# A change to a kernel

A Trainium2 kernel in Tile. Each change is traced through the code before it is run; then its result is given, and at the end why.

## The inputs

From the reference program:

~~~python
D_MODEL = 1024
BATCH = 1
SEQ = 256
DEPTH = 2
MIX_WIDTH = D_MODEL
MLA_HEADS = 8
MLA_V = (MIX_WIDTH // 2) // MLA_HEADS
MLA_NOPE = 64
MLA_ROPE = 32
MLA_Q_LORA = D_MODEL // 4
MLA_KV_LORA = D_MODEL // 8
FOX_HEADS = 8
FOX_HEAD_DIM = (MIX_WIDTH // 2) // FOX_HEADS
FOX_W = FOX_HEADS * FOX_HEAD_DIM
IN_SPLITS = (MLA_Q_LORA, MLA_KV_LORA, MLA_ROPE, FOX_W, FOX_W, FOX_W, FOX_HEADS)
IN_COLS = sum(IN_SPLITS)
Q_BLOCK = 128
ROPE_THETA = 10000.0
D_FF = D_MODEL * 7 // 2
N_EXPERTS = 8
TOP_K = 2
EPS = 1e-6
kernel_name = "hybrid_mla_fox_adaln_moe_trunk"
_drawn_inputs = setup_inputs
def setup_inputs(seed: int = 0) -> dict:
    key = jax.random.key(seed)
    ks = jax.random.split(key, 24)
    L, LD, LM = DEPTH, (DEPTH + 1) // 2, DEPTH // 2
    D, F, E = D_MODEL, D_FF, N_EXPERTS
    def nrm(k, shape, scale):
        return jax.random.normal(k, shape, jnp.float32) * scale
    def gain(k, shape):
        return 1.0 + 0.05 * jax.random.normal(k, shape, jnp.float32)
    positions = (jnp.arange(SEQ, dtype=jnp.int32)[None, :]
                 + jax.random.randint(ks[2], (BATCH, 1), 0, 1024, dtype=jnp.int32))
    return {
        "x": nrm(ks[0], (BATCH, SEQ, D), 1.0),
        "c": nrm(ks[1], (BATCH, D), 1.0),
        "positions": positions,
        "ada_w": nrm(ks[3], (L, D, 6 * D), 0.5 * D ** -0.5),
        "ada_b": nrm(ks[4], (L, 6 * D), 0.02),
        "attn_norm_g": gain(ks[5], (L, D)),
        "w_in": nrm(ks[6], (L, D, IN_COLS), D ** -0.5),
        "q_norm_g": gain(ks[7], (L, MLA_Q_LORA)),
        "w_uq": nrm(ks[8], (L, MLA_Q_LORA, MLA_HEADS * (MLA_NOPE + MLA_ROPE)), MLA_Q_LORA ** -0.5),
        "kv_norm_g": gain(ks[9], (L, MLA_KV_LORA)),
        "w_ukv": nrm(ks[10], (L, MLA_KV_LORA, MLA_HEADS * (MLA_NOPE + MLA_V)), MLA_KV_LORA ** -0.5),
        "fox_forget_b": jax.random.uniform(ks[11], (L, FOX_HEADS), jnp.float32, 1.0, 4.0),
        "mla_out_g": gain(ks[12], (L, MLA_HEADS * MLA_V)),
        "fox_out_g": gain(ks[13], (L, FOX_W)),
        "w_o": nrm(ks[14], (L, MIX_WIDTH, D), MIX_WIDTH ** -0.5),
        "ffn_norm_g": gain(ks[15], (L, D)),
        "dense_w_gate": nrm(ks[16], (LD, D, F), D ** -0.5),
        "dense_w_up": nrm(ks[17], (LD, D, F), D ** -0.5),
        "dense_w_down": nrm(ks[18], (LD, F, D), F ** -0.5),
        "router_w": nrm(ks[19], (LM, D, E), D ** -0.5),
        "moe_w_gate": nrm(ks[20], (LM, E, D, F), D ** -0.5),
        "moe_w_up": nrm(ks[21], (LM, E, D, F), D ** -0.5),
        "moe_w_down": nrm(ks[22], (LM, E, F, D), F ** -0.5),
        "final_norm_g": gain(ks[23], (D,)),
    }
def setup_inputs(seed=0):
    import zlib
    import numpy as np
    out = dict(_drawn_inputs(seed))
    spreads = {}
    factors = {'q_norm_g': 5.492, 'mla_out_g': 2.803, 'fox_out_g': 3.305}
    for name, (base, spread) in spreads.items():
        noise = np.random.default_rng([zlib.crc32(name.encode()), seed]).standard_normal(out[name].shape)
        drawn = base * np.exp(spread * noise) if base else spread * noise
        out[name] = __import__('jax').numpy.asarray(drawn.astype(out[name].dtype))
    for name, factor in factors.items():
        out[name] = (out[name] * factor).astype(out[name].dtype)
    return out
~~~

## The kernel

This version passes the check below. Parts that the changes do not touch are left out, as marked.

~~~python
import math
from collections import deque
from contextlib import ExitStack
from functools import partial
import numpy as np
import concourse.bass as bass
import concourse.tile as tile
from concourse import mybir
from concourse.bass import ds
from concourse._compat import with_exitstack
F32 = mybir.dt.float32
F32R = mybir.dt.float32r
BF16 = mybir.dt.bfloat16
I32 = mybir.dt.int32
U32 = mybir.dt.uint32
AF = mybir.ActivationFunctionType
ALU = mybir.AluOpType
AX = mybir.AxisListType
P = 128
D = 1024
KD = D // P
S = 256
NB = S // P
H = 8
HD = 64
ROPE = 32
FF = 3584
NF = FF // P
E = 8
CH = 4
FC = FF // CH
NFC = FC // P
DEPTH = 2
EPS = 1e-6
MLA_SCALE = 96.0 ** -0.5
FOX_SCALE = 0.125
NEG = -1.0e30
CAP = P
V_ADAB, V_ATTN, V_FFN, V_QN, V_KVN, V_OUT, V_FB = 0, 48, 56, 64, 66, 67, 75
V_LAYER = 76
C_ID, C_FREQ, C_PHASE, C_SIGN, C_TRI, C_ONES, C_MASK, C_IOTA = 0, 128, 129, 130, 132, 260, 388, 644
C_ALL = 772
RAW = 2048
RAW_BUFS = 8
SPLIT = 1024
GATES = (2, 5)
FIRST = (0, 0)
HELD = ((1, 5),)
SPLIT_BUFS = 4
MORE_BUFS = 5
LAST = 3
AHEAD = (1, 2)
TWO_PI = 2.0 * math.pi
ROUND = 12582912.0
PI_IN = 3.1415925
def _two_pi_parts():
    a = np.float32(6.28125)
    b = np.float32(np.floor((TWO_PI - float(a)) * 2.0 ** 21) / 2.0 ** 21)
    c = np.float32(TWO_PI - float(a) - float(b))
    return float(a), float(b), float(c)
class Stream:
    def __init__(self, nc, sources, pieces, raw_pool, split_pool, fold):
        self.nc, self.sources, self.pieces = nc, sources, pieces
        self.raw_pool, self.split_pool, self.fold = raw_pool, split_pool, fold
        self.left = [0] * len(sources)
        for u, *_ in pieces:
            self.left[u] += 1
        self.raw, self.pool_of, self.bufs = {}, {}, RAW_BUFS
        self.loaded = self.oldest = self.next_prep = 0
        self.prepped = self.given = self.released = 0
        self.ready, self.late, self.late_by = [], [], 6
        self.turns = [(split_pool, "whi", "wlo", SPLIT_BUFS)] * SPLIT_BUFS
        self.halves, self.held = [], {}
    def extend(self, raws, splits):
        for i in range(MORE_BUFS):
            self.pool_of[self.loaded + i] = raws
        self.bufs += MORE_BUFS
        self.turns.append(splits)
        self.load()
    def load(self, most=None):
        while self.oldest < len(self.sources) and not self.left[self.oldest]:
            self.raw.pop(self.oldest)
            self.oldest += 1
        while self.loaded < min(self.oldest + (most or self.bufs), len(self.sources)):
            src, n = self.sources[self.loaded]
            pool = self.pool_of.setdefault(self.loaded, self.pool_of.get(self.loaded - self.bufs,
                                                                          self.raw_pool))
            t = pool.tile([P, RAW], F32, tag="raw", name=f"raw{self.loaded}")
            self.nc.sync.dma_start(t[:, :n], src)
            self.raw[self.loaded] = t
            self.loaded += 1
    def prep(self, lazy=False):
# ... lines 93 to 104 left out
        else:
            self.turns.append(self.turns.pop(0))
            pool, *tags, bufs = self.turns[-1]
            hi, lo = (pool.tile([P, SPLIT], F32R, tag=tag, name=f"w{i}", bufs=bufs) for tag in tags)
# ... lines 109 to 113 left out
            self.prepped += 1
    def rest(self, n=None):
        n = len(self.ready) if n is None else n
        while len(self.ready) - len(self.halves) < n:
            u, raw, hi, lo = self.halves.pop(0)
            self.nc.vector.tensor_sub(lo, raw, hi.bitcast(F32))
            self.used(u)
    def used(self, u):
        self.left[u] -= 1
        self.load()
    def pump(self, most=None, need=0, lazy=False):
        n = 0
        while self.next_prep < len(self.pieces) and (most is None or n < most):
            if self.pieces[self.next_prep][3] is None:
                ahead = len(self.turns) - (self.prepped >= self.given + need)
                if self.prepped >= self.released + ahead:
                    break
            self.prep(lazy)
            n += 1
    def idle(self, most):
        self.released = self.given
        self.pump(most)
        self.settle()
    def settle(self, every=False):
        left = []
        for item in self.late:
            if every or item[1] <= 0:
                for put in item[0]() or ():
                    put()
            else:
                item[1] -= 1
                left.append(item)
        self.late = left
    def get(self, n=1):
        self.settle()
        self.released = self.given
        self.pump(need=n)
        self.rest(n)
        self.given += n
        got, self.ready = self.ready[:n], self.ready[n:]
        assert len(got) == n
        return got if n > 1 else got[0]
@with_exitstack
def trunk_kernel(ctx: ExitStack, tc: tile.TileContext, x, c, positions, w_early, w_moe, router_w,
                 vecs, ada_b, final_g, consts, out):
    nc = tc.nc
    keep = ctx.enter_context(tc.tile_pool(name="keep", bufs=1))
    raw_pool = ctx.enter_context(tc.tile_pool(name="raws", bufs=RAW_BUFS))
    split_pool = ctx.enter_context(tc.tile_pool(name="splits", bufs=SPLIT_BUFS))
    tiny = ctx.enter_context(tc.tile_pool(name="tiny", bufs=2))
    row_pool = ctx.enter_context(tc.tile_pool(name="rowp", bufs=1))
    acc_pool = ctx.enter_context(tc.tile_pool(name="accs", bufs=1))
    gate_end = ctx.enter_context(ExitStack())
    gate_pool = gate_end.enter_context(tc.tile_pool(name="gate", bufs=1))
    psum = ctx.enter_context(tc.tile_pool(name="psum", bufs=1, space=bass.MemoryType.PSUM))
    ctx.enter_context(tc.manual_schedule())
    def scratch(shape, dtype, name):
        return tiny.tile(shape, dtype, tag="w2", name=name, bufs=4)
    def bank(tag, shape, name):
        return psum.tile(shape, F32, tag=tag, name=name, bufs={"A": 4, "B": 2, "C": 2}[tag])
    c_sb = keep.tile([P, KD], F32, name="c_sb")
    c_line = acc_pool.tile([1, D], F32, tag="acc", name="c_line")
    cn = keep.tile([P, C_ALL], F32, name="cn")
    vc = keep.tile([P, DEPTH * V_LAYER], F32, name="vc")
    x_sb = keep.tile([P, NB, D], F32, name="x_sb")
    rw = keep.tile([P, KD * E + P - E], F32, name="rw")
    pos_i = keep.tile([P, S], I32, name="pos_i")
    mod = [keep.tile([P, 48], F32, name=f"mod{l}") for l in range(DEPTH)]
    rope_t = keep.tile([P, S], F32, name="rope_t")
    eps = keep.tile([P, 1], F32, name="eps")
    one = keep.tile([P, 1], F32, name="one")
    nc.sync.dma_start(c_sb, c)
    nc.sync.dma_start(c_line, bass.AP(tensor=c.tensor, offset=c.offset, ap=[[0, 1], [1, D]]))
    nc.sync.dma_start(pos_i[64:P], bass.AP(tensor=positions.tensor, offset=positions.offset,
                                           ap=[[0, 64], [1, S]]))
    nc.sync.dma_start(cn[:, :C_TRI], consts[:, :C_TRI])
    nc.gpsimd.memset(rw[:, KD * E:], 0.0)
    nc.vector.memset(eps, EPS)
    nc.vector.memset(one, 1.0)
    ident = cn[:, C_ID:C_ID + P]
    tri = cn[:, C_TRI:C_TRI + P]
    ones = cn[:, C_ONES:C_ONES + P]
    mask = cn[:, C_MASK:C_MASK + 2 * P]
    iota = cn[:, C_IOTA:C_IOTA + P]
    def vec(l, at, n):
        return vc[:, l * V_LAYER + at:l * V_LAYER + at + n]
    rows = {}
    def row(src, name, pool, at=0, n=D):
        t = pool.tile([P, n], F32, name=name)
        nc.gpsimd.dma_start(t, bass.AP(tensor=src.tensor, offset=src.offset + at, ap=[[0, P], [1, n]]))
        return t
    c_act = keep.tile([P, KD], F32, name="c_act")
    nc.scalar.activation(c_act, c_sb, AF.Silu)
    nc.scalar.activation(c_line, c_line, AF.Silu)
    fold_bank = ["B"]
    accs = {}
    def fold(w, l, section, k):
        if (l, section) == FIRST:
            for i in range(KD):
                nc.tensor.matmul(first_ps[:, k:k + P], w[:, i * P:(i + 1) * P], c_wide[:, i], start=(i == 0),
                                 stop=(i == KD - 1))
            nc.vector.tensor_add(mod[0][:, section * KD + k:section * KD + k + 1], first_ps[:, k:k + 1],
                                 vec(0, V_ADAB + section * KD + k, 1))
            return None
        if section not in GATES:
            nc.vector.tensor_tensor_reduce(out=w, in0=w, in1=c_row, scale=1.0,
                                           scalar=vec(l, V_ADAB + section * KD + k, 1), op0=ALU.mult,
                                           op1=ALU.add, accum_out=mod[l][:, section * KD + k:section * KD + k + 1])
            return None
        if k == 0:
            accs[l, section] = acc_pool.tile([P, D], F32, name="acc")
            nc.vector.tensor_scalar(accs[l, section], w, c_act[:, k:k + 1], None, ALU.mult)
        else:
            acc = accs[l, section]
            nc.vector.scalar_tensor_tensor(acc, w, c_act[:, k:k + 1], acc, ALU.mult, ALU.add)
        if k < KD - 1:
            return None
        def done():
            def add(hf, ps):
                g = rows[l, section][:, hf * 512:hf * 512 + 512]
                nc.vector.tensor_add(g, g, ps)
            adds = []
            for hf in range(2):
                ps = bank(fold_bank[0], [P, 512], "ps_fold")
                nc.tensor.matmul(ps, ones, accs[l, section][:, hf * 512:hf * 512 + 512], start=True, stop=True)
                adds.append(partial(add, hf, ps))
            return adds
        return done
    sources, pieces = [], []
    def unit(src, parts):
        n = sum(size_of(y) for y in parts)
        sources.append((bass.AP(tensor=src[0].tensor, offset=src[0].offset + src[1], ap=[[n, P], [1, n]]), n))
        o = 0
        for y in parts:
            place[y] = (len(sources) - 1, o)
            o += size_of(y)
        return P * n
    place = {}
    order = early_order()
    at = 0
    for parts in early_units():
        at += unit((w_early, at), parts)
    at = {}
# ... lines 257 to 268 left out
    ws = Stream(nc, sources, pieces, raw_pool, split_pool, fold)
    def mm3(out_, lh, ll, rh, rl, start, stop):
        nc.tensor.matmul(out_, lh, rh, start=start, stop=False)
        nc.tensor.matmul(out_, lh, rl, start=False, stop=False)
        nc.tensor.matmul(out_, ll, rh, start=False, stop=stop)
    def square_sum(src, dst):
        j = scratch([P, 512], BF16, "junk")
        nc.scalar.activation(j, src, AF.Square, accum_out=dst)
    def row_r(ss, n, name, between=None):
        r = tiny.tile([P, 1], F32, name="r_" + name, bufs=4)
        part = eps
        for i in range(ss.shape[1] - 1):
            m = tiny.tile([P, 1], F32, name="rs_m", bufs=4)
            nc.vector.scalar_tensor_tensor(m, ss[:, i:i + 1], 1.0 / n, part, ALU.mult, ALU.add)
            part = m
        if between:
            between()
        nc.scalar.activation(r, ss[:, -1:], AF.Ln, scale=1.0 / n, bias=part)
        nc.scalar.activation(r, r, AF.Exp, scale=-0.5)
        return r
    def row_diag(ss, n, name, between=None):
        r = row_r(ss, n, name, between)
        dg = tiny.tile([P, P], F32, name="diag", bufs=4)
        nc.vector.tensor_scalar(dg, ident, r, None, ALU.mult)
        return r, dg
    def turned(src, b, dg, ps):
        for kk in range(len(ps)):
            for j in range(2):
                k = 2 * kk + j
                nc.tensor.matmul(ps[kk][:, j, b * P:(b + 1) * P], src[:, b, k * P:(k + 1) * P], dg,
                                 start=True, stop=True)
    def turned_x():
        ps = [bank(tag, [P, 2, S], "ps_nt") for tag in "CCBB"]
        for b in range(NB):
            ss = tiny.tile([P, 2], F32, name="ss", bufs=4)
            for hf in range(2):
                square_sum(x_sb[:, b, hf * 512:hf * 512 + 512], ss[:, hf:hf + 1])
            turned(x_sb, b, row_diag(ss, D, "x")[1], ps)
        return ps
    def scale_of(l, at_g, section, pool, name):
        a = pool.tile([P, KD], F32, name=name)
        nc.vector.scalar_tensor_tensor(a, mod[l][:, section * 8:section * 8 + 8], 1.0,
                                       vec(l, at_g, KD), ALU.add, ALU.mult)
        return a
    def split(hi, lo, src):
        nc.scalar.activation(hi, src, AF.Copy)
        nc.vector.tensor_sub(lo, src, hi.bitcast(F32))
    def modulated_T(l, at_g, sc, sh, ps, put, ready=None):
        ws.rest()
        n = len(ps)
        def made(kk, a, by_act):
            hf = scratch([P, 2, S], F32, "hf")
            for j in range(2):
                k = 2 * kk + j
                shift = mod[l][:, sh * KD + k:sh * KD + k + 1]
                if by_act:
                    nc.scalar.activation(hf[:, j], ps[kk][:, j], AF.Identity, scale=a[:, k:k + 1], bias=shift)
                else:
                    nc.vector.tensor_scalar(hf[:, j], ps[kk][:, j], a[:, k:k + 1], shift, ALU.mult, ALU.add)
            return hf
        if ready:
            a = tiny.tile([P, KD], F32, name="a_col")
            for kk in range(n):
                ready(kk)
                k = 2 * kk
                nc.vector.scalar_tensor_tensor(a[:, k:k + 2], mod[l][:, sc * KD + k:sc * KD + k + 2], 1.0,
                                               vec(l, at_g + k, 2), ALU.add, ALU.mult)
                put(kk, made(kk, a, True))
            return
        a = scale_of(l, at_g, sc, tiny, "a_col")
        hf = [made(kk, a, kk % 2) for kk in range(2)]
        for kk in range(n):
            if kk + 2 < n:
                hf.append(made(kk + 2, a, kk % 2))
            put(kk, hf[kk])
    def split_T(hi, lo):
        return lambda kk, hf: split(hi[:, 2 * kk:2 * kk + 2], lo[:, 2 * kk:2 * kk + 2], hf)
    def close(l, section, acc, parts, n, table=None):
        ps = [bank(tag, [P, 2, S], "ps_nt") for tag in "BBCC"]
        ss = [tiny.tile([P, 2], F32, name="ss", bufs=4) for _ in range(NB)]
        rs = []
        for b in range(NB):
            for hf in range(2):
                for i in range(n):
                    parts(i, b, hf)
                c = slice(hf * 512, hf * 512 + 512)
                t = scratch([P, 512], F32, "gated")
                nc.vector.tensor_mul(t, acc[b][hf], rows[l, section][:, c])
                nc.vector.tensor_add(x_sb[:, b, c], x_sb[:, b, c], t)
                square_sum(x_sb[:, b, c], ss[b][:, hf:hf + 1])
            rs.append(row_diag(ss[b], D, "x", ws.rest if b else None))
        if table:
            nc.scalar.preload_act_table_set(table)
        turned(x_sb, 0, rs[0][1], ps)
        turned(x_sb, 1, rs[1][1], ps)
        return ps, [r for r, _ in rs]
    def rope_table():
        ang = scratch([P, S], F32, "ang")
        kf = scratch([P, S], F32, "kf")
        h = slice(64, P)
        nc.vector.tensor_copy(ang[h], pos_i[h])
        nc.vector.tensor_scalar(ang[h], ang[h], cn[h, C_FREQ:C_FREQ + 1], None, ALU.mult)
        nc.vector.tensor_scalar(kf[h], ang[h], 1.0 / TWO_PI, ROUND, ALU.mult, ALU.add)
        nc.vector.tensor_scalar(kf[h], kf[h], -ROUND, None, ALU.add)
        for part in _two_pi_parts():
            nc.vector.scalar_tensor_tensor(ang[h], kf[h], -part, ang[h], ALU.mult, ALU.add)
        nc.vector.tensor_scalar(ang[h], ang[h], cn[h, C_PHASE:C_PHASE + 1], None, ALU.add)
        nc.vector.tensor_scalar(kf[h], ang[h], math.pi, -TWO_PI, ALU.is_gt, ALU.mult)
        nc.vector.tensor_add(ang[h], ang[h], kf[h])
        nc.vector.tensor_scalar(ang[h], ang[h], -PI_IN, PI_IN, ALU.max, ALU.min)
        nc.scalar.activation(rope_t[h], ang[h], AF.Sin, scale=cn[h, C_SIGN:C_SIGN + 1])
    def column_products(hT_hi, hT_lo, ps):
        hi, lo = (x.rearrange("p (k m) -> p k m", k=KD) for x in ws.get())
        for k in range(KD):
            mm3(ps, hi[:, k], lo[:, k], hT_hi[:, k], hT_lo[:, k], k == 0, k == KD - 1)
    def mixer(l, pool, ps_x, loads=None, ready=None):
        hT_hi = pool.tile([P, KD, S], F32R, tag="hi8", name="hT_hi")
        hT_lo = pool.tile([P, KD, S], F32R, tag="lo8", name="hT_lo")
        modulated_T(l, V_ATTN, 1, 0, ps_x, split_T(hT_hi, hT_lo), ready)
        def project(ps):
            column_products(hT_hi, hT_lo, ps)
            after()
        aside = []
        def after():
            ws.idle(2)
            for steps in aside:
                next(steps, None)
        ps_q = bank("A", [P, 2, S], "ps_q")
        ps_k = bank("A", [P, S], "ps_k")
        ps_g = bank("C", [P, S], "ps_g")
        low = [ps_q[:, 0], ps_k, ps_q[:, 1]]
        sq = pool.tile([P, 3, S], F32, tag="sq", name="sq", bufs=1)
        fq = pool.tile([P, H, S], F32, tag="q", name="fq")
        fk = pool.tile([P, H, S], F32, tag="k", name="fk")
        nc.gpsimd.memset(fq[64:96], 1.0)
        nc.gpsimd.memset(fk[64:96], 0.0)
        nc.gpsimd.dma_start(fk[65:66], cn[0:16, C_ONES:C_ONES + P])
        rot = pool.tile([P, S], F32, name="rot")
        cq_hi = pool.tile([P, 3, S], F32R, name="cq_hi")
        cq_lo = pool.tile([P, 3, S], F32R, name="cq_lo")
        def forget():
            def head_rows(name):
                return pool.tile([P, 3 * P], F32, tag="pr", name=name, bufs=3)[0:8, 0:S]
            z, az = head_rows("fz"), head_rows("faz")
            nc.vector.tensor_scalar(z, ps_g[0:8], vec(l, V_FB, 1)[0:8], None, ALU.add)
            nc.vector.scalar_tensor_tensor(az, z, -1.0, z, ALU.mult, ALU.max)
            nc.vector.tensor_mul(rot[64:P], ps_g[64:P], rope_t[64:P])
            yield
            nc.scalar.activation(az, az, AF.Exp, scale=-1.0)
            nc.scalar.activation(az, az, AF.Ln, bias=one[0:8])
            nc.vector.tensor_add(rot[64:96], rot[64:96], rot[96:P])
            yield
            nc.vector.scalar_tensor_tensor(z, z, 0.0, az, ALU.min, ALU.subtract)
            cum = head_rows("fcum")
            nc.vector.tensor_tensor_scan(cum, ones[0:8, 0:1].to_broadcast([8, S]), z, 0.0, ALU.mult, ALU.add)
            yield
            fp, fn = head_rows("fp"), head_rows("fn")
            nc.vector.tensor_scalar(fp, cum, 1.0 / FOX_SCALE, None, ALU.mult)
            nc.vector.tensor_scalar(fn, cum, -1.0 / FOX_SCALE, None, ALU.mult)
            nc.gpsimd.dma_start(fq[65:66], fp)
            nc.gpsimd.dma_start(fk[64:65], fn)
        def norm_low_rank():
            yield
            ps_m = bank("B", [P, 2, S], "ps_m")
            for m in range(2):
                nc.tensor.matmul(ps_m[:, 0], ones, sq[:, m], start=(m == 0), stop=(m == 1))
            nc.tensor.matmul(ps_m[:, 1], ones, sq[:, 2], start=True, stop=True)
            yield
            r = pool.tile([P, 2, S], F32, name="r_lr")
            for m, n in enumerate((256, 128)):
                nc.scalar.activation(r[:, m], ps_m[:, m], AF.Ln, scale=1.0 / n, bias=eps)
            nc.scalar.activation(r, r, AF.Exp, scale=-0.5)
            yield
            cf = pool.tile([P, 3, S], F32, tag="sq", name="cf", bufs=1)
            for m in range(3):
                nc.vector.scalar_tensor_tensor(cf[:, m], low[m],
                                               vec(l, V_QN + m, 1), r[:, m // 2], ALU.mult, ALU.mult)
            yield
            split(cq_hi, cq_lo, cf)
        project(ps_g)
        aside.append(forget())
        for m in range(3):
            project(low[m])
            nc.scalar.activation(sq[:, m], low[m], AF.Square)
        aside.append(norm_low_rank())
        for dst in (fq, fk):
            for g in range(2):
                ps = bank("A", [P, 2, S], "ps_f")
                for m in range(2):
                    project(ps[:, m])
                nc.vector.tensor_copy(dst[0:64, 4 * g:4 * g + 4:2], ps[0:64])
                nc.scalar.activation(dst[0:64, 4 * g + 1:4 * g + 4:2], ps[64:P], AF.Copy)
        q, k = None, None
        sums = pool.tile([P, 2, NB, H], F32, name="sums")
        heads = [(1, h) for h in range(H)] + [(0, h) for h in range(H)]
        prob, probT, o_ps = {}, {}, {}
        def score(g, h):
            qt, kt, n, sc = (fq, fk, 96, FOX_SCALE) if g else (q, k, 96, MLA_SCALE)
            ps = bank("A", [P, 3 * P], "ps_s")
            nc.tensor.matmul(ps[:, 0:P], qt[:n, h, 0:P], kt[:n, h, 0:P], start=True, stop=True)
            nc.tensor.matmul(ps[:, P:], qt[:n, h, P:S], kt[:n, h], start=True, stop=True)
            sm = pool.tile([P, 3 * P], F32, name="sm", bufs=2)
            mx = tiny.tile([P, NB], F32, name="mx", bufs=3)
            pr = pool.tile([P, 3 * P], F32, tag="pr", name="pr", bufs=3)
            for i, (c0, c1) in enumerate(((0, P), (P, 3 * P))):
                nc.vector.tensor_tensor_reduce(out=sm[:, c0:c1], in0=ps[:, c0:c1],
                                               in1=mask[:, (1 - i) * P:], scale=-sc, scalar=3.0e38,
                                               op0=ALU.add, op1=ALU.min, accum_out=mx[:, i:i + 1])
                nc.scalar.activation(pr[:, c0:c1], sm[:, c0:c1], AF.Exp, scale=-1.0,
                                     bias=mx[:, i:i + 1], accum_out=sums[:, g, i, h:h + 1])
            prob[g, h] = pr
        v = [pool.tile([P, NB, 512], F32, name=f"v{g}") for g in range(2)]
        ps_v = [bank("A", [P, 512], "ps_v") for _ in range(NB)]
        for kk in range(4):
            hi, lo = ws.get()
            for j in range(2):
                kd = 2 * kk + j
# ... lines 486 to 496 left out
        def latent():
            nonlocal q, k
            ws.rest()
            q = pool.tile([P, H, S], F32, tag="q", name="q")
            k = pool.tile([P, H, S], F32, tag="k", name="k")
# ... lines 502 to 535 left out
        onT_hi = pool.tile([P, KD, S], F32R, tag="hi8", name="onT_hi")
        onT_lo = pool.tile([P, KD, S], F32R, tag="lo8", name="onT_lo")
        def turn(g, h):
            pr = prob.pop((g, h))
            ps = bank("B", [P, 3 * P], "ps_t")
            for i in range(3):
                nc.tensor.transpose(ps[:, i * P:(i + 1) * P], pr[:, i * P:(i + 1) * P], ident)
            pt = pool.tile([P, 3 * P], F32, name="pt", bufs=2)
            nc.scalar.activation(pt, ps, AF.Copy)
            probT[g, h] = pt
        def weigh(g, h):
            if h == 0:
                o_ps[g] = [bank("C", [P, 512], "ps_o") for _ in range(NB)]
            pt = probT.pop((g, h))
            d = slice(h * HD, min(h + 2, H) * HD)
            nc.tensor.matmul(o_ps[g][0][:, d], pt[:, 0:P], v[g][:, 0, d], start=True, stop=True)
            nc.tensor.matmul(o_ps[g][1][:, d], pt[:, P:2 * P], v[g][:, 0, d], start=True, stop=False)
            nc.tensor.matmul(o_ps[g][1][:, d], pt[:, 2 * P:], v[g][:, 1, d], start=False, stop=True)
        o_sb, o_dg = {}, {}
        def group_sums(g):
            rec = pool.tile([P, NB, H], F32, name="rec", bufs=2)
            nc.vector.reciprocal(rec, sums[:, g])
            o_sb[g] = pool.tile([P, NB, 512], F32, name="o_sb")
# ... lines 559 to 563 left out
            for b in range(NB):
                ss = tiny.tile([P, 1], F32, name="ss_o", bufs=4)
                square_sum(o_sb[g][:, b], ss)
                o_dg[g].append(row_diag(ss, 512, "o")[1])
        def group_T(g, between=None):
# ... lines 569 to 571 left out
            def high(kk, j):
                i = 4 * g + 2 * kk + j
                nc.scalar.activation(onT_hi[:, i], ps[kk][:, j], AF.Copy, scale=vec(l, V_OUT + i, 1))
            def low(kk, j):
                i = 4 * g + 2 * kk + j
                nc.vector.scalar_tensor_tensor(onT_lo[:, i], ps[kk][:, j], vec(l, V_OUT + i, 1),
                                               onT_hi[:, i].bitcast(F32), ALU.mult, ALU.subtract)
# ... lines 579 to 586 left out
        def out_part(kd, w, b, hf, start, stop):
            hi, lo = w
            t = slice(b * P, (b + 1) * P)
            c = slice(hf * 512, hf * 512 + 512)
            mm3(acc[b][hf], onT_hi[:, kd, t], onT_lo[:, kd, t], hi[:, c], lo[:, c], start, stop)
        def out_first(kd):
            if not acc:
                acc.extend([bank("A", [P, 512], "ps_w") for _ in range(2)] for _ in range(NB))
            w = ws.get()
            for b in range(NB):
                for hf in range(2):
                    out_part(kd, w, b, hf, kd == 4, False)
        n = len(heads)
        for i in range(len(AHEAD), n + 3):
# ... lines 601 to 604 left out
            if i < n:
                score(*heads[i])
            else:
                out_first(4 + i - n)
            if i >= 3:
# ... lines 610 to 618 left out
        ws.idle(1)
        group_T(0, partial(ws.pump, 1, SPLIT_BUFS))
        out_first(0)
        last = ws.get(3)
        ws.settle(True)
        ws.pump(1, need=1)
        return close(l, 2, acc, lambda i, b, hf: out_part(1 + i, last[i], b, hf, False, i == 2), 3,
                     "silu_and_others" if l == 0 else None)
    def dense(l, pool, ps_x):
        hT_hi = pool.tile([P, KD, S], F32R, name="dT_hi")
        hT_lo = pool.tile([P, KD, S], F32R, name="dT_lo")
        modulated_T(l, V_FFN, 4, 3, ps_x, split_T(hT_hi, hT_lo))
        acc = [[bank("A", [P, 512], "ps_d") for _ in range(2)] for _ in range(NB)]
        fold_bank[0] = "C"
        gs = {}
        def down(j, w, b, hf):
            t = slice(b * P, (b + 1) * P)
            c = slice(hf * 512, hf * 512 + 512)
            mm3(acc[b][hf], gs[j][0][:, t], gs[j][1][:, t], w[0][:, c], w[1][:, c], j == 0, j == NF - 1)
        for j in range(NF):
            ps = bank("B", [P, 2, S], "ps_gu")
            for i in range(2):
                column_products(hT_hi, hT_lo, ps[:, i])
                ws.idle(2)
            if 0 < j < NF - LAST + 1:
                w = ws.get()
                for b in range(NB):
                    for hf in range(2):
                        down(j - 1, w, b, hf)
                ws.idle(2)
            s = pool.tile([P, S], F32, name="silu", bufs=2)
            nc.scalar.activation(s, ps[:, 0], AF.Silu)
            nc.vector.tensor_mul(s, s, ps[:, 1])
            g_hi = pool.tile([P, S], F32R, name="dg_hi", bufs=LAST + 1)
            g_lo = pool.tile([P, S], F32R, name="dg_lo", bufs=LAST + 1)
            split(g_hi, g_lo, s)
            gs[j] = (g_hi, g_lo)
        last = ws.get(LAST)
        ws.settle(True)
        ws.pump(1, need=1)
        nc.scalar.preload_act_table_set("natural_log_exp_and_others")
        fold_bank[0] = "B"
        return close(l, 5, acc, lambda i, b, hf: down(NF - LAST + i, last[i], b, hf), LAST)
    def experts(l, outer, ps_x, rs):
        a = scale_of(l, V_FFN, 4, outer, "a_moe")
        xn = [outer.tile([P, NB, D], BF16, name=f"xn{i}") for i in range(3)]
        ident16 = outer.tile([P, P], BF16, name="ident16")
        tri16 = outer.tile([P, P], BF16, name="tri16")
        ones16 = outer.tile([P, P], BF16, name="ones16")
        for dst, src in ((ident16, ident), (tri16, tri), (ones16, ones)):
            nc.gpsimd.tensor_copy(dst, src)
        posm = outer.tile([P, NB, E], F32, name="posm")
        gates = outer.tile([P, NB, E], F32, name="gates")
        most = outer.tile([P, 1], I32, name="most")
        def shift_col(k):
            return mod[l][:, 24 + k:25 + k]
        back, xe = {}, {}
        def pick(e):
            pk = outer.tile([P, NB, CAP], BF16, name="pick")
# ... lines 678 to 684 left out
            bt = outer.tile([P, S], F32R if e + 1 < E else F32, tag="back", name="back", bufs=2)
# ... lines 686 to 688 left out
        with tc.tile_pool(name="route", bufs=1, reuse_waits="tile") as pool:
            hT = pool.tile([P, KD, S], F32, name="rT")
            rest = [pool.tile([P, D], F32, name="rest", bufs=2) for _ in range(NB)]
# ... lines 692 to 711 left out
            lg = pool.tile([P, NB, E], F32, name="lg")
            top = pool.tile([P, NB, E], F32, name="top")
            ix = pool.tile([P, NB, E], U32, name="ix")
            ixf = pool.tile([P, NB, 2], F32, name="ixf")
            w = outer.tile([P, 4, NB], F32, name="w")
            oh = outer.tile([P, 2, NB, E], F32, name="oh")
            sel = pool.tile([P, NB, E], BF16, name="sel")
# ... lines 719 to 742 left out
            def gating():
                nc.vector.tensor_scalar(w[:, 2], w[:, 1], 1.0, None, ALU.add)
                nc.vector.reciprocal(w[:, 2], w[:, 2])
                nc.vector.tensor_mul(w[:, 3], w[:, 1], w[:, 2])
                of = outer.tile([P, 2, NB, E], F32, name="of")
                for j in range(2):
                    nc.vector.tensor_tensor(of[:, j], oh[:, j],
                                            w[:, 2 + j, :, None].to_broadcast([P, NB, E]), ALU.mult)
                nc.vector.tensor_add(gates, of[:, 0], of[:, 1])
# ... lines 752 to 758 left out
        with tc.tile_pool(name="moe", bufs=1, reuse_waits="tile") as pool:
            def gather(e, pk):
                for k0 in range(0, KD, 2):
                    hi = pool.tile([P, 2, CAP], F32R, name=f"xe_hi{k0}")
                    lo = pool.tile([P, 2, CAP], F32R, name=f"xe_lo{k0}")
# ... lines 764 to 779 left out
            def wide(e, ps):
                for k in range(KD):
                    xe_hi, xe_lo = xe[e][k]
                    hi, lo = ws.get()
                    n = FC // 2
                    for lh, w in ((xe_hi, hi), (xe_hi, lo), (xe_lo, hi)):
                        for hf in range(2):
                            nc.tensor.matmul(ps[hf][:, :n], lh, w[:, hf * n:(hf + 1) * n],
                                             start=(k == 0 and lh is xe_hi and w is hi),
                                             stop=(k == KD - 1 and lh is xe_lo))
                    yield k
            y_ps, jobs = {}, deque()
            def step():
                job = jobs.popleft() if jobs else None
                if job is not None:
                    job()
            def turn(pend):
# ... lines 797 to 799 left out
                if (e, ch) == (E - 1, CH - 1):
                    groups = [(f, min(f + 2, NFC), [pool.tile([P, 2, CAP], F32R, name=f"xe_{w}{f}")
                                                    for w in ("hi", "lo")]) for f in range(0, NFC, 2)]
                else:
                    whole = [pool.tile([P, NFC, CAP], F32R, name=f"g_{w}") for w in ("hi", "lo")]
# ... lines 805 to 830 left out
            def finish(e):
                bt = back.pop(e)
                y = {}
                def gated(hf):
                    y[hf] = [scratch([P, 512], F32, "yt")]
                    nc.vector.tensor_mul(y[hf][0], y_ps[e][hf], rows[l, 5][:, hf * 512:hf * 512 + 512])
                def high(hf):
                    y[hf].append(scratch([P, 512], F32R, "y_hi"))
                    nc.scalar.activation(y[hf][1], y[hf][0], AF.Copy)
                def low(hf):
                    y[hf].append(scratch([P, 512], F32R, "y_lo"))
                    nc.vector.tensor_sub(y[hf][2], y[hf][0], y[hf][1].bitcast(F32))
                def scatter(b, hf):
                    ps = bank("B", [P, 512], "ps_sc")
                    t = slice(b * P, (b + 1) * P)
                    nc.tensor.matmul(ps, bt[:, t], y[hf][1], start=True, stop=False)
                    nc.tensor.matmul(ps, bt[:, t], y[hf][2], start=False, stop=True)
                    xs = x_sb[:, b, hf * 512:hf * 512 + 512]
                    nc.vector.scalar_tensor_tensor(xs, ps, gates[:, b, e:e + 1], xs, ALU.mult, ALU.add)
# ... lines 850 to 854 left out
            def last_rows(e, fg):
# ... lines 856 to 862 left out
                for b in range(NB):
                    ss = tiny.tile([P, 2], F32, name="ss", bufs=4)
# ... lines 865 to 882 left out
            for e in range(E):
                for ch in range(CH):
# ... lines 885 to 893 left out
                    act = pool.tile([P, FC], F32, name="act")
# ... lines 895 to 909 left out
                    def product():
                        if halves:
                            h, up = halves.popleft()
                            nc.vector.tensor_mul(h, h, up)
# ... lines 914 to 935 left out
            fg = raw_pool.tile([P, RAW], F32, tag="raw", name="fg")[:, :D]
# ... lines 937 to 940 left out
    def overflow(l, hT, posm, gating, gates, most, late):
        n = nc.values_load(most[0:1, 0:1], min_val=0, max_val=S)
        with tc.If(n > CAP):
# ... lines 944 to 947 left out
            def rows_of(e, o, n_):
                return wall[ds(e, 1), o:o + P * n_].rearrange("a (p n) -> p (a n)", p=P)
            with tc.For_i(0, E, 1) as e:
                acc = [[bank("A", [P, 512], "ps_oa") for _ in range(2)] for _ in range(NB)]
                for ch in range(CH):
# ... lines 953 to 960 left out
                    for f in range(NFC):
                        c = slice(f * P, (f + 1) * P)
                        ps = bank("B", [P, 2, S], "ps_og")
                        for i, g in enumerate("gu"):
                            w = acc_pool.tile([P, KD, P], F32, tag=("c_row", "acc")[i], name=f"o{g}")
# ... lines 966 to 973 left out
                        w = acc_pool.tile([P, D], F32, tag="c_row", name="od")
# ... lines 975 to 981 left out
                for b in range(NB):
                    for hf in range(2):
                        t = scratch([P, 512], F32, "ogated")
                        nc.vector.tensor_add(t, late[hf], rows[l, 5][:, hf * 512:hf * 512 + 512])
                        nc.vector.tensor_mul(t, acc[b][hf], t)
                        xs = x_sb[:, b, hf * 512:hf * 512 + 512]
                        nc.vector.scalar_tensor_tensor(xs, t, more[:, b, ds(e, 1)], xs, ALU.mult,
                                                       ALU.add)
    def gate_row(l, section):
        pool = gate_pool if section == 2 else row_pool
        rows[l, section] = pool.tile([P, D], F32, tag=f"gate{section}", name=f"gate{section}_{l}")
        nc.sync.dma_start(rows[l, section],
                          bass.AP(tensor=ada_b.tensor, offset=ada_b.offset + l * 6 * D + section * D,
                                  ap=[[0, P], [1, D]]))
    nc.sync.dma_start(vc, vecs)
    ws.load(1)
    nc.sync.dma_start(x_sb, x.rearrange("(b p) d -> p b d", p=P))
    ws.load()
    c_row = acc_pool.tile([P, D], F32, name="c_row")
    c_wide = row_pool.tile([P, KD, P], F32, tag="gate5", name="c_wide")
    every = tiny.tile([1, P], F32, tag="diag", name="every", bufs=4)
    nc.gpsimd.memset(every, 1.0)
    nc.gpsimd.memset(c_wide, 0.0)
    nc.vector.tensor_copy(c_wide[:, :, 0:1], c_act.rearrange("p (k o) -> p k o", o=1))
    for hf in range(2):
        ps = bank("A", [P, 512], "ps_c")
        c = slice(hf * 512, hf * 512 + 512)
        nc.tensor.matmul(ps, every, c_line[:, c], start=True, stop=True)
        nc.scalar.activation(c_row[:, c], ps, AF.Copy)
    first_ps = bank("A", [P, P + KD], "ps_fold")
    rope_table()
    nc.scalar.preload_act_table_set("natural_log_exp_and_others")
    ws.pump(2)
    ps_x = turned_x()
    def ready(kk):
        if kk == 0:
            ws.pump(2)
        elif kk < 3:
            ws.pump(4)
        else:
            nc.sync.dma_start(cn[:, C_TRI:], consts[:, C_TRI:])
            ws.pump(3)
            ws.rest()
            ws.pump(2)
    def more_loads():
        nc.sync.dma_start(rw[:, :KD * E], router_w.rearrange("p k e -> p (k e)"))
        gate_row(0, 2)
        gate_row(0, 5)
    with tc.tile_pool(name="mix0", bufs=1, reuse_waits="tile") as pool:
        ps_x, _ = mixer(0, pool, ps_x, more_loads, ready)
    gate_row(1, 2)
    with tc.tile_pool(name="ffn0", bufs=1, reuse_waits="tile") as pool:
        ps_x, _ = dense(0, pool, ps_x)
    gate_row(1, 5)
    with tc.tile_pool(name="mix1", bufs=1, reuse_waits="tile") as pool:
        ps_x, rs = mixer(1, pool, ps_x)
    gate_end.close()
    more_raws = ctx.enter_context(tc.tile_pool(name="raws2", bufs=MORE_BUFS, reuse_waits="tile"))
    ws.extend(more_raws, (acc_pool, "c_row", "acc", 1))
    with tc.tile_pool(name="ffn1", bufs=1, reuse_waits="tile") as outer:
        experts(1, outer, ps_x, rs)
def size_of(piece):
    return FC if piece[0] in ("g", "u") else 1024
def woven(pieces, folds):
    out, n = [], 0
    for i, x in enumerate(pieces):
        out.append(x)
        upto = (i + 1) * len(folds) // len(pieces)
        out += folds[n:upto]
        n = upto
    return out
def ada(l, *sections):
    return [("ada", l, s, k) for s in sections for k in range(KD)]
def early_order():
    order = [("ada", 0, s, k) for k in range(KD) for s in (1, 0)]
    order[14:] = [("in", 0, 0, 3), *order[:13:-1]]
    for l in range(DEPTH):
        into = [("in", l, 0, 3)] * l + [("in", l, u, m) for u in range(4) for m in range(4) if (u, m) != (0, 3)]
        low = [("uq", l, 0), ("uq", l, 1), ("ukv", l)]
        wo = [("wo", l, k) for k in (4, 5, 6, 7, 0, 1, 2, 3)]
        if l == 0:
            order += woven(into, ada(0, 4, 3)) + low + ada(0, 2) + wo
            ffn = []
            for j in range(NF):
                ffn += [("dg", j), ("du", j)]
                if 0 < j < NF - LAST + 1:
                    ffn.append(("dd", j - 1))
            order += woven(ffn, ada(0, 5) + ada(1, 2, 4, 1, 0, 3))
            order += [("dd", NF - LAST + i) for i in range(LAST)]
        else:
            order += woven(into, ada(1, 5)) + low + wo
    return order
def early_units():
    units, half = [], {}
    alone = (("in", 0, 0, 3), ("ada", 0, 0, KD - 1), ("ada", 0, 1, KD - 1))
    for x in early_order():
        kind = x[0] == "ada"
        if x in alone:
            units.append([x])
        elif kind in half:
            half.pop(kind).append(x)
        else:
            units.append([x])
            half[kind] = units[-1]
    return units
def moe_units(e, ch):
    g, u = ([(w, e, ch, k) for k in range(KD)] for w in "gu")
    d = [("d", e, ch, f) for f in range(NFC)]
    return [w[i:i + 2] for w in (g, u, d) for i in range(0, len(w), 2)]
def moe_order():
    order, prev = [], []
    for e in range(E):
        for ch in range(CH):
            order += [(w, e, ch, k) for w in "gu" for k in range(KD)] + prev
            prev = [("d", e, ch, f) for f in range(NFC)]
    return order + prev
MOE_CHUNK = P * (2 * KD * FC + NFC * D)
def lay_out(inputs):
    f = {k: np.asarray(v) for k, v in inputs.items()}
    def stationary(w):
        k, n = w.shape
        return w.reshape(k // P, P, n // P, P).transpose(2, 1, 0, 3)
    def moving(w):
        k, n = w.shape
        return w.reshape(k // P, P, n)
    part = {}
    for l in range(DEPTH):
        a = f["ada_w"][l].reshape(P, KD, 6, D)
        for _, _, s, k in ada(l, *range(6)):
            part["ada", l, s, k] = (a[:, k, s] if s in GATES else
                                    a[:, :, s, k * P:(k + 1) * P] if (l, s) == FIRST else
# ... lines 1113 to 1141 left out
    def joined(units):
        return np.concatenate([np.concatenate([part[x].reshape(P, -1) for x in u], 1).reshape(-1)
                               for u in units])
    w_early = joined(early_units())
    w_moe = joined([u for e in range(E) for ch in range(CH) for u in moe_units(e, ch)])
    def col(a):
        return a.reshape(-1, P).T
# ... lines 1149 to 1157 left out
    cn = np.zeros((P, C_ALL), np.float32)
# ... lines 1159 to 1165 left out
    cn[64:, C_FREQ] = np.tile(freq, 4)
# ... lines 1167 to 1175 left out
def kernel(**inputs):
# ... lines 1177 to 1181 left out
    for name, a in lay_out(inputs).items():
        a = np.ascontiguousarray(a)
        arrays[f"in_{name}_dram"] = a
        args.append(nc.dram_tensor(f"in_{name}_dram", a.shape, mybir.dt.from_np(a.dtype),
                                   kind="ExternalInput").ap())
    args.append(nc.dram_tensor("out_0_dram", (S, D), F32, kind="ExternalOutput").ap())
# ... lines 1188 to 1192 left out
~~~

## The check

Each version is built for the chip and then run in the instruction-level simulator with its race detector on. The run must end, and the outputs must be finite and agree with the reference within bounds. A version can fail by a data race, a semaphore race, a deadlock, NaN or inf, wrong values, a read of memory that it has not written, or a refusal by the build. The simulator fills memory that was never written with NaN and refuses most reads of bytes that still belong to an earlier tile. Tile gives a tile its slot at its first write; tiles of one tag take their slots in the order in which the code first writes them, while other ready work may be reordered; a deadlock over slots is found when the kernel is built. The race detector takes semaphore waits and drains, with what follows from them, as order. Queue order serves between TensorE's matmuls and transposes, except in the row-tile case below; on another engine it does not order a compute instruction's write after an earlier compute instruction's read, whatever the distance. It also counts as data races, when nothing orders them, two engines on one PSUM bank and 32-partition quadrant, reads included; two matmuls from different row tiles of one tiling mode into one bank and quadrant; and two Pool instructions in which different Q7 cores both read or both write the same 16 partitions, the cores being counted from each operand's start partition. A wait on an engine's compute instruction covers its earlier compute instructions. Most reads of SBUF or PSUM bytes last written under another tensor's name are refused, padding included.

## Change 1, to the kernel above

~~~diff
--- before.py
+++ after.py
@@ -209,11 +209,11 @@
     accs = {}
     def fold(w, l, section, k):
         if (l, section) == FIRST:
+            ps = bank("A", [P, P], "ps_fold")
             for i in range(KD):
-                nc.tensor.matmul(first_ps[:, k:k + P], w[:, i * P:(i + 1) * P], c_wide[:, i], start=(i == 0),
-                                 stop=(i == KD - 1))
-            nc.vector.tensor_add(mod[0][:, section * KD + k:section * KD + k + 1], first_ps[:, k:k + 1],
-                                 vec(0, V_ADAB + section * KD + k, 1))
+                nc.tensor.matmul(ps, w[:, i * P:(i + 1) * P], c_wide[:, i], start=(i == 0), stop=(i == KD - 1))
+            at = section * KD + k
+            nc.scalar.activation(mod[0][:, at:at + 1], ps[:, 0:1], AF.Identity, bias=vec(0, V_ADAB + at, 1))
             return None
         if section not in GATES:
             nc.vector.tensor_tensor_reduce(out=w, in0=w, in1=c_row, scale=1.0,
@@ -313,36 +313,43 @@
     def split(hi, lo, src):
         nc.scalar.activation(hi, src, AF.Copy)
         nc.vector.tensor_sub(lo, src, hi.bitcast(F32))
-    def modulated_T(l, at_g, sc, sh, ps, put, ready=None):
+    def modulated_T(l, at_g, sc, sh, ps, hi, lo):
         ws.rest()
         n = len(ps)
-        def made(kk, a, by_act):
+        a = scale_of(l, at_g, sc, tiny, "a_col")
+        def made(kk):
             hf = scratch([P, 2, S], F32, "hf")
             for j in range(2):
                 k = 2 * kk + j
                 shift = mod[l][:, sh * KD + k:sh * KD + k + 1]
-                if by_act:
+                if kk % 2:
                     nc.scalar.activation(hf[:, j], ps[kk][:, j], AF.Identity, scale=a[:, k:k + 1], bias=shift)
                 else:
                     nc.vector.tensor_scalar(hf[:, j], ps[kk][:, j], a[:, k:k + 1], shift, ALU.mult, ALU.add)
             return hf
-        if ready:
-            a = tiny.tile([P, KD], F32, name="a_col")
-            for kk in range(n):
-                ready(kk)
-                k = 2 * kk
-                nc.vector.scalar_tensor_tensor(a[:, k:k + 2], mod[l][:, sc * KD + k:sc * KD + k + 2], 1.0,
-                                               vec(l, at_g + k, 2), ALU.add, ALU.mult)
-                put(kk, made(kk, a, True))
-            return
-        a = scale_of(l, at_g, sc, tiny, "a_col")
-        hf = [made(kk, a, kk % 2) for kk in range(2)]
+        hf = [made(kk) for kk in range(2)]
         for kk in range(n):
             if kk + 2 < n:
-                hf.append(made(kk + 2, a, kk % 2))
-            put(kk, hf[kk])
-    def split_T(hi, lo):
-        return lambda kk, hf: split(hi[:, 2 * kk:2 * kk + 2], lo[:, 2 * kk:2 * kk + 2], hf)
+                hf.append(made(kk + 2))
+            split(hi[:, 2 * kk:2 * kk + 2], lo[:, 2 * kk:2 * kk + 2], hf[kk])
+    def first_modulated_T(ps, hi, lo, steps):
+        a = tiny.tile([P, KD], F32, name="a_col")
+        k, rest = 0, None
+        for n, bring in steps:
+            bring()
+            if rest:
+                rest()
+            c = slice(k, k + n)
+            nc.vector.scalar_tensor_tensor(a[:, c], mod[0][:, KD + k:KD + k + n], 1.0, vec(0, V_ATTN + k, n),
+                                           ALU.add, ALU.mult)
+            hf = scratch([P, n, S], F32, "hf")
+            for j in range(n):
+                nc.scalar.activation(hf[:, j], ps[(k + j) // 2][:, (k + j) % 2], AF.Identity,
+                                     scale=a[:, k + j:k + j + 1], bias=mod[0][:, k + j:k + j + 1])
+            nc.scalar.activation(hi[:, c], hf, AF.Copy)
+            rest = partial(nc.vector.tensor_sub, lo[:, c], hf, hi[:, c].bitcast(F32))
+            k += n
+        rest()
     def close(l, section, acc, parts, n, table=None):
         ps = [bank(tag, [P, 2, S], "ps_nt") for tag in "BBCC"]
         ss = [tiny.tile([P, 2], F32, name="ss", bufs=4) for _ in range(NB)]
@@ -381,10 +388,13 @@
         hi, lo = (x.rearrange("p (k m) -> p k m", k=KD) for x in ws.get())
         for k in range(KD):
             mm3(ps, hi[:, k], lo[:, k], hT_hi[:, k], hT_lo[:, k], k == 0, k == KD - 1)
-    def mixer(l, pool, ps_x, loads=None, ready=None):
+    def mixer(l, pool, ps_x, loads=None, steps=None):
         hT_hi = pool.tile([P, KD, S], F32R, tag="hi8", name="hT_hi")
         hT_lo = pool.tile([P, KD, S], F32R, tag="lo8", name="hT_lo")
-        modulated_T(l, V_ATTN, 1, 0, ps_x, split_T(hT_hi, hT_lo), ready)
+        if steps:
+            first_modulated_T(ps_x, hT_hi, hT_lo, steps)
+        else:
+            modulated_T(l, V_ATTN, 1, 0, ps_x, hT_hi, hT_lo)
         def project(ps):
             column_products(hT_hi, hT_lo, ps)
             after()
@@ -445,10 +455,22 @@
                                                vec(l, V_QN + m, 1), r[:, m // 2], ALU.mult, ALU.mult)
             yield
             split(cq_hi, cq_lo, cf)
-        project(ps_g)
+        if steps:
+            both = [(ps, *(x.rearrange("p (k m) -> p k m", k=KD) for x in w)) for ps, w in zip((ps_g, low[0]), ws.get(2))]
+            for ks in (range(KD - 1), range(KD - 1, KD)):
+                for ps, hi, lo in both:
+                    for k in ks:
+                        mm3(ps, hi[:, k], lo[:, k], hT_hi[:, k], hT_lo[:, k], k == 0, k == KD - 1)
+            after()
+            nc.sync.dma_start(cn[:, C_TRI:], consts[:, C_TRI:])
+        else:
+            project(ps_g)
         aside.append(forget())
         for m in range(3):
-            project(low[m])
+            if m or not steps:
+                project(low[m])
+            else:
+                after()
             nc.scalar.activation(sq[:, m], low[m], AF.Square)
         aside.append(norm_low_rank())
         for dst in (fq, fk):
@@ -627,7 +649,7 @@
     def dense(l, pool, ps_x):
         hT_hi = pool.tile([P, KD, S], F32R, name="dT_hi")
         hT_lo = pool.tile([P, KD, S], F32R, name="dT_lo")
-        modulated_T(l, V_FFN, 4, 3, ps_x, split_T(hT_hi, hT_lo))
+        modulated_T(l, V_FFN, 4, 3, ps_x, hT_hi, hT_lo)
         acc = [[bank("A", [P, 512], "ps_d") for _ in range(2)] for _ in range(NB)]
         fold_bank[0] = "C"
         gs = {}
@@ -1008,27 +1030,21 @@
         c = slice(hf * 512, hf * 512 + 512)
         nc.tensor.matmul(ps, every, c_line[:, c], start=True, stop=True)
         nc.scalar.activation(c_row[:, c], ps, AF.Copy)
-    first_ps = bank("A", [P, P + KD], "ps_fold")
     rope_table()
     nc.scalar.preload_act_table_set("natural_log_exp_and_others")
     ws.pump(2)
     ps_x = turned_x()
-    def ready(kk):
-        if kk == 0:
-            ws.pump(2)
-        elif kk < 3:
-            ws.pump(4)
-        else:
-            nc.sync.dma_start(cn[:, C_TRI:], consts[:, C_TRI:])
-            ws.pump(3)
-            ws.rest()
-            ws.pump(2)
+    def last():
+        ws.pump(3)
+        ws.rest()
+        ws.pump(1)
+    steps = [(2, partial(ws.pump, n)) for n in (2, 4, 4)] + [(1, partial(ws.pump, 2)), (1, last)]
     def more_loads():
         nc.sync.dma_start(rw[:, :KD * E], router_w.rearrange("p k e -> p (k e)"))
         gate_row(0, 2)
         gate_row(0, 5)
     with tc.tile_pool(name="mix0", bufs=1, reuse_waits="tile") as pool:
-        ps_x, _ = mixer(0, pool, ps_x, more_loads, ready)
+        ps_x, _ = mixer(0, pool, ps_x, more_loads, steps)
     gate_row(1, 2)
     with tc.tile_pool(name="ffn0", bufs=1, reuse_waits="tile") as pool:
         ps_x, _ = dense(0, pool, ps_x)
@@ -1054,9 +1070,10 @@
     return [("ada", l, s, k) for s in sections for k in range(KD)]
 def early_order():
     order = [("ada", 0, s, k) for k in range(KD) for s in (1, 0)]
-    order[14:] = [("in", 0, 0, 3), *order[:13:-1]]
+    order[14:] = [("in", 0, 0, 3), ("ada", 0, 0, KD - 1), ("in", 0, 0, 0), ("ada", 0, 1, KD - 1)]
     for l in range(DEPTH):
-        into = [("in", l, 0, 3)] * l + [("in", l, u, m) for u in range(4) for m in range(4) if (u, m) != (0, 3)]
+        into = [("in", l, u, m) for u, m in [(0, 3)] + [(u, m) for u in range(4) for m in range(3 + (u > 0))]]
+        into = [y for y in into if y not in order]
         low = [("uq", l, 0), ("uq", l, 1), ("ukv", l)]
         wo = [("wo", l, k) for k in (4, 5, 6, 7, 0, 1, 2, 3)]
         if l == 0:
@@ -1073,7 +1090,7 @@
     return order
 def early_units():
     units, half = [], {}
-    alone = (("in", 0, 0, 3), ("ada", 0, 0, KD - 1), ("ada", 0, 1, KD - 1))
+    alone = (("in", 0, 0, 3), ("in", 0, 0, 0), ("ada", 0, 0, KD - 1), ("ada", 0, 1, KD - 1))
     for x in early_order():
         kind = x[0] == "ada"
         if x in alone:
~~~

### Trace

**Step 1. The hunks in order.**
(a) `fold`, FIRST branch: a `[P, P]` bank of tag "A" per piece replaces the shared `first_ps`. The add into `mod[0]` moves from VectorE to a ScalarE `AF.Identity` with a pointer bias.
(b) `modulated_T` loses `ready` and takes `hi, lo`. The new `first_modulated_T` runs `steps`; it uses tag "w2" scratch, `a_col`, and `hT_hi`/`hT_lo`.
(c) `mixer` chooses between the two.
(d) The first two column products become one interleaved pair from `ws.get(2)`; the load of `cn[:, C_TRI:]` now stands after them.
(e) The loop over `low` skips its first product when `steps` is set.
(f) The `dense` call is adapted.
(g) `first_ps` and `ready` go; `last` and `steps` arrive.
(h) `early_order`: `("in", 0, 0, 0)` moves forward and `into` is filtered.
(i) `early_units`: `("in", 0, 0, 0)` becomes a unit of its own.

**Step 2. The fold banks.** Do eight `ps_fold` tiles fit in four "A" slots? Earlier "A" tiles are the two `ps_c`, each read by a ScalarE copy. Fold k=0 and k=1 take the other slots, k=2 and k=3 take those of `ps_c`, and k=4 takes that of fold 0, whose only reader is the activation emitted right after its matmuls. `ps_q` and `ps_k` are first written after fold 7. No cycle appears, since each reader stands before the next claimant.
Column: `c_wide[:, :, 0:1]` holds the values and the rest is zero, so the product lies in column 0, which `ps[:, 0:1]` reads. ScalarE may read PSUM and write fp32 to SBUF, and its bias may be a `[128,1]` pointer, as the Trainium skill's "ScalarE: Activation LUTs" allows. `at` is local to `fold`.

**Step 3. Are the modulation columns ready at each step?** The head of the order is (1,0),(0,0),(1,1),(0,1) and so on, as (section, k). The earlier `ws.pump(2)` makes k=0. Step 0 pumps 2: k=1, and uses columns 0 and 1. Step 1 pumps 4: k=2 and 3. Step 2 pumps 4: k=4 and 5. Step 3 pumps 2: k=6, with n=1. `last` pumps 3: `in 0 0 3`, `ada 0 0 7`, `in 0 0 0`; then `rest()`, then one more: `ada 0 1 7`. Column 7 of both sections is then written. The widths sum to 2+2+2+1+1 = 8. The limit in `pump` does not bind: at the two weights `prepped` is 0 and 1 against `ahead` of 3. The inside of `prep` is partly left out.

**Step 4. Shapes and scratch.** `hf` is `[P, n, S]`, `hi[:, c]` and `lo[:, c]` have the same extent, and `ps[(k + j) // 2][:, (k + j) % 2]` picks k=6 as `ps[3][:, 0]` and k=7 as `ps[3][:, 1]`. The delayed `rest` keeps one `hf` alive past the next `bring`; tag "w2" has four slots. The last `rest()` writes `lo` for k=7. This place is closed.

**Step 5. The stream.** Does `ws.get(2)` return the right pair? Weight order is `in 0 0 3`, `in 0 0 0`, matching `(ps_g, low[0])`. Inside `get`, `prepped` is 2 and `ahead` is 4 − 1 = 3, so a third weight is prepared and the fourth stops at 3 >= 3. `rest(2)` leaves two whole weights. `after()` then sets `released` to 2 once both products are emitted, so no live split slot is retaken. For l=0 `into` drops the two moved names; for l=1 it begins with `("in", 1, 0, 3)` and keeps 16. Nothing is lost.
Pairing parity changes: after 14 "in" and 3 "low" pieces, `ukv` shares a unit with `("wo", 0, 4)`, with four `ada` units between. Eight raw buffers cover that.

**Step 6. The interleaved groups.** `ps_g` is in tag "C", `ps_q[:, 0]` in tag "A": two banks, so the `start` of one does not clear the bits of the other. `ps_q[:, 1]` starts only after the group of `ps_q[:, 0]` has stopped. `ps_g` takes the bank of `ps_nt` 0, whose readers come earlier in `first_modulated_T`. `forget` gets its first step in the second `after()`, after `ps_g` is complete.

**Step 7. The moved constant load.** Who reads `cn` from `C_TRI` = 132 on, and is any read now before the load? At the start only `nc.sync.dma_start(cn[:, :C_TRI], consts[:, :C_TRI])` runs, columns 0 to 131. The rest was loaded by `ready(3)`, inside `modulated_T`. That load now stands in `mixer` after `after()`, below the products.
Between the two places `mixer` has, unchanged, `nc.gpsimd.dma_start(fk[65:66], cn[0:16, C_ONES:C_ONES + P])`. `C_ONES` is 260, so it reads columns 260 to 387 of partitions 0 to 15. In program order the new sequence is `first_modulated_T`, then the allocation of `ps_q`, the memsets of `fq` and `fk`, this DMA, then the products, and only then the load.
Is there another writer? No printed line writes those columns before; `steps` contains only pumps and a `rest`, and the weight stream writes raw tiles, split tiles, `mod` and accumulators.

**Step 8. What the read meets.** Tile derives dependencies from the order traced. With no earlier writer of columns 260 to 387, the DMA's read of them has nothing to wait for; the later load becomes a write after this read, and is held behind it. So on every schedule the DMA reads bytes of `cn` that were never written, NaN in the simulator. They land in row 65 of `fk`, which `score(1, h)` takes with n = 96. Each forgetting head's scores would therefore be NaN even if the read were let through.

**Step 9. Other readers of those columns.** `ones` in `norm_low_rank` and `forget`'s scan, and `mask` in `score`, come after the load, so they are served. `rope_table` uses columns 128 to 130. `row_diag` uses `ident`. Only the `fk` DMA is stranded.

**Step 10. Weighing.** Banks, stream order, shapes and the column order of `mod` hold on the printed lines. The one fault is certain: the `fk` row of ones is copied from `cn` before `consts[:, C_TRI:]` is loaded. The forecast is a read of memory that was never written, its later trace being NaN in the scores.

Verdict before the run: it reads memory that it has not written, or goes out of bounds (chance of passing: 4 in 100).

### Result

The version read memory that it had not written, or went out of bounds.

~~~text
RuntimeError: Attempt to read data for sbuf tensor cn_83 (id: 8) accessed memory that's uninitialized
~~~

## Trying a fix

Steps 7 and 8 found it: `cn_83` is tile `cn`, and its unwritten bytes are columns 260 to 387 behind `fk[65:66]`. A repair can place that copy behind the load. Moving the copy, not the load, keeps the constants behind the first two products.

~~~diff
--- before.py
+++ after.py
@@ -413,5 +413,4 @@
         nc.gpsimd.memset(fq[64:96], 1.0)
         nc.gpsimd.memset(fk[64:96], 0.0)
-        nc.gpsimd.dma_start(fk[65:66], cn[0:16, C_ONES:C_ONES + P])
         rot = pool.tile([P, S], F32, name="rot")
         cq_hi = pool.tile([P, 3, S], F32R, name="cq_hi")
@@ -466,4 +465,5 @@
         else:
             project(ps_g)
+        nc.gpsimd.dma_start(fk[65:66], cn[0:16, C_ONES:C_ONES + P])
         aside.append(forget())
         for m in range(3):
~~~

The copy now follows the load of `cn[:, C_TRI:]` in program order, so it gets a wait on it. It still follows the memset of `fk[64:96]` and precedes every `score`. The Pool queue waits longer, but nothing the load needs stands behind the copy on printed lines, so no cycle is expected. The remaining risk is a second fault in the new weight order, or in the left-out lines of `prep`, hidden by this early stop; that is judged small. Chance of passing: 87 in 100.

The patched version passed the check.

The run confirms that the copy into `fk[65:66]`, issued after the load of `cn[:, C_TRI:]`, reads written bytes, and that no second fault stops the check; the patched version was not run on a chip. The patch cures the fault and keeps every part of the change. It gives up only the early issue of the copy on the Pool queue, in both layers. By the printed order the end of `forget()`, beside its two other copies, would serve too.

## Why change 1 failed

What protected the copy in the kernel above was its place after `modulated_T`, whose `ready(3)` had issued the load. The rule, no read before the write, is in the check; the code decides the case, since Tile orders accesses as traced and a later load can only become a write after the read.

A chip would be exposed too: the row would take whatever SBUF held, right or wrong, and the later load does not refresh it. No chip run is shown.

The trace in hindsight. Steps 7 and 8 decided it, and they hold: they follow the moved load to its new place and find the stranded DMA between the old place and the new. Step 9 rightly finds no other such reader. Recounted and holding: eight folds over four "A" slots, step widths summing to 8, the stop at 3 >= 3 in `get(2)`, and 14 "in" plus 3 "low" pieces pairing `ukv` with `("wo", 0, 4)`. Steps 3 and 5 lean on `prep`, which is partly left out. The patched version keeps the bank, stream and pairing changes, so those doubts are settled for the simulator only. The NaN scores of step 8 are not run, since the read was refused first.

To carry over. When a load of constants is moved later, list every reader of its columns that lies between the old and the new place, small DMAs on other queues included, and see that its columns are written before it in program order: move the reader below the load, or keep the load of those columns above it.
